# A change to a kernel

A Trainium2 kernel in Tile. Each change is traced through the code before it is run; then its result is given, and at the end why.

## The inputs

From the reference program:

~~~python
D_MODEL = 1024
BATCH = 1
SEQ = 128
DEPTH = 2
DEC_BATCH = 1
DEC_SEQ = 512
PAST_LEN = 128
GRID_W = 64
POS_BASE = 10000.0
EPS = 1e-6
N_MOD = 9
D_FF = 2816
N_HEADS_A = 16
HEAD_DIM_A = 64
D_INNER_A = N_HEADS_A * HEAD_DIM_A
N_GROUPS_A = 2
D_STATE = 128
CONV_A = 5
SSD_CHUNK = 128
D_XBC = D_INNER_A + 2 * N_GROUPS_A * D_STATE
POOL_WINDOWS = (2, 4, 8, 16)
N_POOL_GROUPS = len(POOL_WINDOWS)
POOL_GROUP_DIM = 128
D_POOL = N_POOL_GROUPS * POOL_GROUP_DIM
D_IN_EVEN = D_INNER_A + D_XBC + 2 * N_HEADS_A + D_POOL
D_OUT_EVEN = D_INNER_A + D_POOL
N_HEADS_C = 8
MLP_CHUNK = 128
D_C = 1024
HEAD_DIM_C = D_C // N_HEADS_C
D_D = 1024
CONV_D = 31
D_IN_ODD = 2 * D_C + 2 * D_D
D_OUT_ODD = D_C + D_D
N_EVEN = (DEPTH + 1) // 2
N_ODD = DEPTH // 2
kernel_name = 'hybrid_ssd_pool_gmlp_conformer_diffusion_step'
_first_inputs = setup_inputs
_narrow_inputs = setup_inputs
~~~

The reference program's inputs, by name, type and shape:

~~~text
x_prompt: float32 [1, 128, 1024]
x_sample: float32 [1, 512, 1024]
c: float32 [1, 1024]
state_ssd: float32 [1, 1, 2, 16, 64, 128]
c_ctx: float32 [1024]
w_mod: float32 [2, 1024, 9216]
b_mod: float32 [2, 9216]
norm_g: float32 [2, 3, 1024]
ffn_w_gate: float32 [2, 2, 1024, 2816]
ffn_w_up: float32 [2, 2, 1024, 2816]
ffn_w_down: float32 [2, 2, 2816, 1024]
ev_w_in: float32 [1, 1024, 3104]
ev_conv_w: float32 [1, 5, 1536]
ev_conv_b: float32 [1, 1536]
ev_dt_bias: float32 [1, 2, 16]
ev_a_log: float32 [1, 2, 16]
ev_d_skip: float32 [1, 16]
ev_ssd_norm_g: float32 [1, 1024]
ev_pool_w: float32 [1, 4, 128, 128]
ev_pool_scale: float32 [1, 512]
ev_w_out: float32 [1, 1536, 1024]
od_w_in: float32 [1, 1024, 4096]
od_v_ln_g: float32 [1, 1024]
od_v_ln_b: float32 [1, 1024]
od_sp_w: float32 [1, 8, 128, 128]
od_sp_b: float32 [1, 8, 128]
od_dw_w: float32 [1, 31, 1024]
od_dw_b: float32 [1, 1024]
od_cn_g: float32 [1, 1024]
od_cn_b: float32 [1, 1024]
od_w_out: float32 [1, 2048, 1024]
final_norm_g: float32 [1024]
~~~

## The kernel

This version passes the check below. Parts that the changes do not touch are left out, as marked.

~~~python
from contextlib import ExitStack
import numpy as np
import concourse.bass as bass
import concourse.bacc as bacc
import concourse.tile as tile
from concourse import mybir
from concourse.bass_utils import run_bass_kernel_spmd
F32 = mybir.dt.float32
F32R = mybir.dt.float32r
AF = mybir.ActivationFunctionType
ALU = mybir.AluOpType
PSUM = bass.MemoryType.PSUM
P = 128
D = 1024
KC = 8
T = 640
TH = 320
NP_TOK = 128
NCH = 5
DFF = 2816
NJ = 22
DEPTH = 2
# ... lines 23 to 31 stand in the diff
CONV_A = 5
CONV_D = 31
A, B = 0, 1
SL = (slice(0, TH), slice(TH, T))
SEGS = (((0, 128, 1), (128, 320, 0)), ((320, 640, 0),))
CV = {}
_o = 0
for _n, _w in (("b_mod", 2 * 72), ("norm_g", 2 * 3 * 8), ("final_g", 8), ("ev_cw", 5 * 12), ("ev_cb", 12),
               ("ssd_g", 8), ("pool_s", 4), ("dskip", 8), ("dw_w", 31 * 8), ("dw_b", 8), ("cn_g", 8),
               ("cn_b", 8), ("vln_g", 8), ("vln_b", 8)):
# ... lines 42 to 44 left out
def build(tc, ap):
    nc = tc.nc
    V, S, TE, G = nc.vector, nc.scalar, nc.tensor, nc.gpsimd
    ctx = ExitStack()
    with ctx:
        ctx.enter_context(tc.manual_schedule(engines={mybir.EngineType.PE}))
        cpool = ctx.enter_context(tc.tile_pool(name="consts", bufs=1))
        wpool = ctx.enter_context(tc.tile_pool(name="weights", bufs=1))
        spool = ctx.enter_context(tc.tile_pool(name="slabs", bufs=24))
        tpool = ctx.enter_context(tc.tile_pool(name="temps", bufs=8))
        pspool = ctx.enter_context(tc.tile_pool(name="psum", bufs=8, space=PSUM))
        state = {"pool": None, "ctx": None, "raw": None}
        uid = [0]
        def nm(p):
            uid[0] += 1
            return f"{p}_{uid[0]}"
# ... lines 61 to 73 stand in the diff
            return tpool.tile([P, cols], dt, tag="t", name=nm("tmp"))
        def psum(cols=512):
            return pspool.tile([P, cols], F32, tag="ps", name=nm("ps"))
        cv = cpool.tile([P, NCV], F32, name="cv")
        cst = cpool.tile([P, 3, P], F32, name="cst")
# ... lines 79 to 84 stand in the diff
        G.memset(ones_1, 1.0)
        G.memset(eps_t, EPS)
        def cvc(name, i):
            o = CV[name] + i
            return cv[:, o:o + 1]
        units = {}
        plan = []
        def add_unit(key, src, n, m):
            units[key] = (src, n, m)
            plan.append(key)
        for L in range(DEPTH):
            def ffn_units(f):
                for gi, (j0, j1) in enumerate(GROUPS):
# ... lines 98 to 111 left out
            else:
# ... lines 113 to 115 left out
                for q in range(2):
                    for kp in range(4):
                        add_unit(("ov", q, kp), ap["wov"][q, kp], 2, 512)
                for j in range(8):
                    add_unit(("ou", j), ap["woi"][j], 8, 128)
                for m in range(8):
                    add_unit(("ooc", m), ap["woo"][m, :, 0:8 * P], 8, 128)
                for m in range(8):
                    add_unit(("ood", m), ap["woo"][m, :, 8 * P:16 * P], 8, 128)
            ffn_units(1)
        loaded = {}
        wpos = [0]
# ... lines 128 to 141 stand in the diff
                wpos[0] += 1
        index = {k: i for i, k in enumerate(plan)}
        def W(key):
            prefetch(index[key] + LOOK)
            return loaded[key]
        mst = {}
        def open_mod():
            mst["ctx"] = ExitStack()
            mst["pool"] = mst["ctx"].enter_context(tc.tile_pool(name=nm("modw"), bufs=1, side="right",
                                                                reuse_waits="tile"))
            mst["crow"] = [mst["pool"].tile([P, D], F32, tag=f"crow{i}", name=nm("crow")) for i in range(2)]
            for i, t in enumerate(mst["crow"]):
                nc.scalar.dma_start(out=t, in_=ap["cc"][i].partition_broadcast(P))
                S.activation(out=t, in_=t, func=AF.Silu)
        def close_mod():
            mst["ctx"].close()
        def mod_items():
            for L in range(DEPTH):
                for idxs in ((0, 1), (2,), (3, 4), (5,), (6, 7), (8,)):
                    if L == 0 and idxs == (0, 1):
                        continue
                    for c in range(KC):
                        for idx in idxs:
                            yield L, idx, c
# ... lines 166 to 172 stand in the diff
                V.tensor_tensor_reduce(out=junk, in0=w, in1=mst["crow"][cond], scale=1.0,
                                       scalar=cvc("b_mod", L * 72 + idx * KC + c), op0=ALU.mult, op1=ALU.add,
                                       accum_out=mod[:, L, idx, c, cond:cond + 1])
            m = mod[:, L, idx, c, :]
            if idx in (1, 4, 7):
                V.tensor_scalar(out=m, in0=m, scalar1=1.0, scalar2=cvc("norm_g", (L * 3 + idx // 3) * 8 + c),
                                op0=ALU.add, op1=ALU.mult)
            elif idx in (2, 8):
                V.tensor_scalar(out=m, in0=m, scalar1=0.5, scalar2=None, op0=ALU.mult)
            done.add((L, idx, c))
        def pump(n):
            for _ in range(n):
                it = next(items, None)
# ... lines 186 to 194 left out
        acc = [None, None]
        def stats(H, src):
            sq = tmp()
            S.activation(out=sq, in_=src, func=AF.Square)
            if acc[H] is None:
                acc[H] = sq
            else:
                V.tensor_add(acc[H], acc[H], sq)
        def finish(H):
            ps = psum()
            TE.matmul(ps[:, :TH], lhsT=ones_d, rhs=acc[H], start=True, stop=True)
            rs = tmp()
            S.activation(out=rs, in_=ps[:, :TH], func=AF.Sqrt, bias=eps_t)
            V.reciprocal(rs, rs)
            acc[H] = None
            return rs
# ... lines 211 to 213 left out
        def apply_mod(H, c, rs, L, isc, ish, hnh, hnl):
            t = tmp()
            o = SL[H].start
            for (a, b, cond) in SEGS[H]:
                V.scalar_tensor_tensor(out=t[:, a - o:b - o], in0=x[c][:, a:b], scalar=mcol(L, isc, c, cond),
                                       in1=rs[:, a - o:b - o], op0=ALU.mult, op1=ALU.mult)
                S.activation(out=hnh[c][:, a:b], in_=t[:, a - o:b - o], func=AF.Identity,
                             bias=mcol(L, ish, c, cond))
                V.scalar_tensor_tensor(out=hnl[c][:, a:b], in0=t[:, a - o:b - o], scalar=mcol(L, ish, c, cond),
                                       in1=hnh[c][:, a:b], op0=ALU.add, op1=ALU.subtract)
        def mm3(ps, wh, wl, xh, xl, start, stop):
            TE.matmul(ps, lhsT=wh, rhs=xh, start=start, stop=False)
            TE.matmul(ps, lhsT=wh, rhs=xl, start=False, stop=False)
            TE.matmul(ps, lhsT=wl, rhs=xh, start=False, stop=stop)
        def run_units(H, keys, hnh, hnl, kouter=False, mid=None):
            pss = []
            ws = []
            for key in keys:
                ws.append(W(key))
                pss.append(psum())
# ... lines 234 to 240 stand in the diff
                        one(i, k)
                    if mid and k in mid:
                        mid[k]()
            else:
                for i in range(len(keys)):
                    for k in range(8):
                        one(i, k)
            return pss
        def x_update(H, m, ps, L, gidx):
            o = SL[H].start
            for (a, b, cond) in SEGS[H]:
                V.scalar_tensor_tensor(out=x[m][:, a:b], in0=ps[:, a - o:b - o], scalar=mcol(L, gidx, m, cond),
                                       in1=x[m][:, a:b], op0=ALU.mult, op1=ALU.add)
        def out_task(H, m, key, sh, sl, L, gidx, last):
            wh, wl = W(key)
# ... lines 256 to 262 stand in the diff
        def out_phase(keys, sh, sl, L, gidx, last, nxt=None, lag=3):
            if not last:
                for m in range(8):
                    for H in (A, B):
                        out_task(H, m, keys[m], sh, sl, L, gidx, False)
                return None
            seq = []
            for i in range(8 + lag):
                if i < 8:
                    seq.append((A, i))
                if i >= lag:
                    seq.append((B, i - lag))
# ... lines 275 to 300 stand in the diff
        def startup(keys):
            sctx = ExitStack()
            sp = sctx.enter_context(tc.tile_pool(name="startup", bufs=1, side="right"))
            ccol = sp.tile([P, 2 * KC], F32, name="ccol")
            nc.scalar.dma_start(out=ccol, in_=ap["ccol"])
# ... lines 306 to 333 left out
            def block(b):
# ... lines 335 to 343 left out
                for q in range(4):
                    TE.matmul(pt[:, 2 * q:2 * q + 2], lhsT=r[:, q * P:(q + 1) * P], rhs=msel, start=True, stop=True)
                for q in range(2):
                    c = 2 * b + q
                    V.tensor_scalar(out=mod[:, 0, 0, c, :], in0=pt[:, 2 * q:2 * q + 2], scalar1=cvc("b_mod", c),
                                    scalar2=None, op0=ALU.add)
                    m = mod[:, 0, 1, c, :]
                    V.tensor_scalar(out=m, in0=pt[:, 4 + 2 * q:6 + 2 * q], scalar1=cvc("b_mod", KC + c), scalar2=1.0,
                                    op0=ALU.add, op1=ALU.add)
                    V.tensor_scalar(out=m, in0=m, scalar1=cvc("norm_g", c), scalar2=None, op0=ALU.mult)
            rs = {}
            rs[A] = finish(A)
            rs[B] = finish(B)
            hnh = [slab(F32R) for _ in range(KC)]
# ... lines 358 to 373 stand in the diff
            isc, ish, ig = (1, 0, 2) if f == 0 else (7, 6, 8)
            keys = [[("g", L, f, j), ("u", L, f, j)] for j in range(NJ)]
            hh, hl = {}, {}
            def post(H, j, pg, pu):
                if j not in hh:
                    hh[j] = slab(F32R, "p")
                    hl[j] = slab(F32R, "p")
                sg = tmp()
                S.activation(out=sg, in_=pg[:, :TH], func=AF.Silu)
                V.tensor_mul(sg, sg, pu[:, :TH])
# ... lines 384 to 390 stand in the diff
                for H in (A, B):
                    pu, = run_units(H, keys[1][1:], hnh, hnl)
# ... lines 393 to 399 stand in the diff
                post(A, 1, pa[2], pa[3])
                pb = run_units(B, keys[0] + keys[1], hnh, hnl, kouter=True)
                post(B, 0, pb[0], pb[1])
                post(B, 1, pb[2], pb[3])
            for gi, (j0, j1) in enumerate(GROUPS):
                for j in range(max(j0, 2), j1):
                    for H in (A, B):
                        pg, pu = run_units(H, keys[j], hnh, hnl)
                        post(H, j, pg, pu)
                    pump(3 if (L, f) == (0, 0) else 2)
                if gi < len(GROUPS) - 1:
# ... lines 411 to 413 left out
            def last(nxt):
                j0, j1 = GROUPS[-1]
                out_phase([("d", L, f, len(GROUPS) - 1, m) for m in range(8)], [hh[j] for j in range(j0, j1)],
                          [hl[j] for j in range(j0, j1)], L, ig, True, nxt)
            return last
        def c5(t):
            return t.rearrange("p (c t) -> p c t", t=P)
        def psum5():
            return ((psum(), 0, 3), (psum(), 3, 5))
        def ps5_at(ps, c, rows=slice(0, P)):
            t, c0, _ = ps[0] if c < 3 else ps[1]
            return t[rows, (c - c0) * P:(c - c0 + 1) * P]
        def even(prev):
            first = [("ei", "dt"), ("ei", 0), ("ei", 1), ("ei", 2)]
# ... lines 428 to 434 stand in the diff
            def pad_tile(n, zeros):
                t = ph.tile([P, n], F32, tag="s", name=nm("pad"))
                for a, b in zeros:
                    G.memset(t[:, a:b], 0.0)
                return t
            def fill(H, ps, pad, p0, s0):
                o = SL[H].start
                for (a, b, cond) in SEGS[H]:
                    d = a + p0 if cond == 1 else a - P + s0
                    S.copy(pad[:, d:d + b - a], ps[:, a - o:b - o])
# ... lines 445 to 448 left out
            def conv_post(H, u, ps):
# ... lines 450 to 454 left out
                pad = pads.pop(u)
                ci = u + 8 if u < 4 else u - 4
                ac = ph.tile([P, 642], F32, tag="s", name=nm("cacc"))
# ... lines 458 to 471 left out
            def pool_post(H, u, ps):
# ... lines 473 to 478 left out
                pad = pads.pop(u)
                cur = pad
                lo, hi = 0, 664
                sh = 1
                for step in range(g + 1):
                    nx = ph.tile([P, 664], F32, tag="s", name=nm("pl"))
                    if step == 0:
                        V.tensor_add(nx[:, 1:664], pad[:, 0:663], pad[:, 1:664])
                        lo, hi = 1, 664
                    else:
                        V.tensor_add(nx[:, lo + sh:hi - sh], cur[:, lo:hi - 2 * sh], cur[:, lo + 2 * sh:hi])
                        lo, hi = lo + sh, hi - sh
# ... lines 491 to 498 left out
            def pool_mm(g):
                yph[g] = slab(F32R)
                ypl[g] = slab(F32R)
                for H in (A, B):
                    ps = psum()
                    TE.matmul(ps[:, :TH], lhsT=poolw[:, g, :], rhs=pooled[g][:, SL[H]], start=True, stop=True)
                    t = tmp()
                    S.activation(out=t, in_=ps[:, :TH], func=AF.Copy, scale=cvc("pool_s", g))
                    split(t, yph[g][:, SL[H]], ypl[g][:, SL[H]])
# ... lines 508 to 522 left out
            wst = big("wst", [P, NCH, 32])
# ... lines 524 to 526 left out
            def dt_chain():
                ps = psum()
                pv = ps[:, :160].rearrange("p (c h) -> p c h", h=32)
# ... lines 530 to 534 left out
                bias = hrow[:, 0:1, :].to_broadcast([P, NCH, 32])
# ... lines 536 to 548 left out
            def cum_chain():
# ... lines 550 to 558 left out
                pv = pc[:, :160].rearrange("p (c h) -> p c h", h=32)
# ... lines 560 to 580 left out
            def b_chain(g):
                ps = psum5()
                for c in range(NCH):
                    TE.matmul(ps5_at(ps, c), lhsT=bc[g][:, c * P:(c + 1) * P], rhs=ident, start=True, stop=True)
                btok[g] = slab(F32, "p")
                for t, c0, c1 in ps:
                    S.copy(btok[g][:, c0 * P:c1 * P], t[:, :(c1 - c0) * P])
            def score_chain(g):
                ps = psum5()
                for c in range(NCH):
                    TE.matmul(ps5_at(ps, c), lhsT=bc[g][:, c * P:(c + 1) * P], rhs=bc[2 + g][:, c * P:(c + 1) * P],
                              start=True, stop=True)
                sle[g], sge[g] = slab(F32, "p"), slab(F32, "p")
                for t, c0, c1 in ps:
                    n = c1 - c0
                    for dst, tri in ((sle[g], tri_le), (sge[g], tri_ge)):
                        V.tensor_mul(c5(dst)[:, c0:c1, :], c5(t[:, :n * P]),
                                     tri[:, None, :].to_broadcast([P, n, P]))
            dt_post(A, pa[0])
            for i in range(3):
                conv_post(A, i, pa[1 + i])
            pb = run_units(B, first, hnh, hnl, kouter=True)
            dt_post(B, pb[0])
# ... lines 604 to 610 stand in the diff
                    conv_post(H, u, ps)
                if u in side:
                    side[u]()
            def z_task(H, j):
                def f():
# ... lines 616 to 622 stand in the diff
                    ps, = run_units(H, [("ei", 20 + g)], hnh, hnl)
                    pool_post(H, 20 + g, ps)
                return f
            fillers = [z_task(H, j) for j in range(8) for H in (A, B)]
            fillers += [pool_task(H, g) for g in range(4) for H in (A, B)]
            def fill_one():
                if fillers:
                    fillers.pop(0)()
            xt, hf, hb, yps = {}, {}, {}, {}
            def tr_part(j):
                hf[j], hb[j] = slab(F32, "p"), slab(F32, "p")
                nc.sync.dma_start(out=hf[j][:, P:2 * P], in_=ap["st"][0, :, j * P:(j + 1) * P])
                nc.sync.dma_start(out=hb[j][:, 4 * P:5 * P], in_=ap["st"][1, :, j * P:(j + 1) * P])
                ps = psum5()
                for c in range(NCH):
                    TE.matmul(ps5_at(ps, c), lhsT=xs[j][:, c * P:(c + 1) * P], rhs=ident, start=True, stop=True)
# ... lines 639 to 653 stand in the diff
                                  rhs=xw[:, c * P:(c + 1) * P], start=True, stop=True)
                    pst.append(p)
                fin = ph.tile([P, 2, P], F32, tag="fin", name=nm("fin"), bufs=1)
                for d in range(2):
                    S.copy(fin[:, d, :], pst[d][:, 0:P])
                nc.sync.dma_start(out=ap["ns"][:, :, j * P:(j + 1) * P].rearrange("d n q -> n d q"), in_=fin)
                for i in range(3):
                    for e in range(2):
# ... lines 662 to 664 left out
                        V.scalar_tensor_tensor(out=c5(hf[j])[:, c + 1, q], in0=c5(hf[j])[:, c, q],
# ... lines 666 to 672 left out
            def head_part(h):
# ... lines 674 to 693 left out
                for c in range(NCH):
                    S.activation(out=c5(Gm)[:, c, :], in_=c5(sge[g])[:, c, :], func=AF.Copy,
                                 scale=dt[:, c, 16 + h:17 + h])
# ... lines 697 to 701 left out
            def y_part(j):
                yp = psum5()
                for c in range(NCH):
                    for w in range(3 if c > 0 else 1):
                        for e in range(2):
                            q = slice(e * 64, e * 64 + 64)
                            Gm, ctf, ctb = heads[2 * j + e]
                            l, r = ((xt[j], Gm), (hf[j], ctf), (hb[j], ctb))[w]
                            TE.matmul(ps5_at(yp, c, q), lhsT=c5(l)[:, c, q], rhs=c5(r)[:, c, :],
                                      start=(w == 0), stop=(w == 2 or c == 0))
                for t, c0, c1 in yp:
                    sl = slice(c0 * P, c1 * P)
                    V.scalar_tensor_tensor(out=xs[j][:, sl], in0=xs[j][:, sl], scalar=cvc("dskip", j),
                                           in1=t[:, :(c1 - c0) * P], op0=ALU.mult, op1=ALU.add)
                    V.tensor_mul(z[j][:, sl], z[j][:, sl], xs[j][:, sl])
# ... lines 717 to 731 stand in the diff
                if j < 7:
                    st_part(j + 1)
                    if j == 3:
# ... lines 735 to 748 stand in the diff
            yah, yal = [], []
            for j in range(8):
                yah.append(slab(F32R, "p"))
                yal.append(slab(F32R, "p"))
            for H in (A, B):
                for j in range(8):
                    t = tmp()
                    V.scalar_tensor_tensor(out=t, in0=z[j][:, SL[H]], scalar=cvc("ssd_g", j), in1=rs_y[H],
                                           op0=ALU.mult, op1=ALU.mult)
                    split(t, yah[j][:, SL[H]], yal[j][:, SL[H]])
            def last(nxt):
                out_phase([("eoa", m) for m in range(8)], yah, yal, 0, 5, True, nxt)
            return last
        def odd(prev):
            first = [("oga", 0), ("ogg", 0), ("oga", 1), ("ogg", 1)]
# ... lines 764 to 807 stand in the diff
                    for a, b in ((0, 15), (143, 158), (670, 685)):
                        G.memset(t[:, a:b], 0.0)
                    pads[j] = t
                sg = tmp()
                S.activation(out=sg, in_=pgg[:, :TH], func=AF.Sigmoid)
                o = SL[H].start
# ... lines 814 to 821 stand in the diff
            glu_post(B, 0, pb[0], pb[1])
            glu_post(B, 1, pb[2], pb[3])
            for j in range(2, 8):
# ... lines 825 to 831 stand in the diff
                          start=True, stop=True)
                for h in range(4 * hh, 4 * hh + 4):
                    V.scalar_tensor_tensor(out=spb[:, h, :], in0=ps[:, (h % 4) * P:(h % 4 + 1) * P],
                                           scalar=cvc("vln_b", h), in1=spb[:, h, :], op0=ALU.mult, op1=ALU.add)
            for q in range(2):
                pv = [psum() for _ in range(NCH)]
                for kp in range(4):
                    wh, wl = W(("ov", q, kp))
                    for kk in range(2):
# ... lines 841 to 856 stand in the diff
                V.tensor_scalar(out=vbig[:, c, :], in0=vbig[:, c, :], scalar1=vmv[:, c, 0:1], scalar2=vrs[:, c, :],
# ... lines 858 to 917 stand in the diff
        pv = ffn(0, 0, None)
        pv = even(pv)
        pv = ffn(0, 1, pv)
# ... lines 921 to 934 stand in the diff
    return np.ascontiguousarray(a.reshape(-1, P).T)
def constants():
    f = np.float32
    eye = np.eye(P, dtype=f)
# ... lines 939 to 942 left out
    quarter = D // 4
    freqs = np.exp((f(-np.log(10000.0)) * np.arange(quarter, dtype=f) / f(quarter)).astype(f)).astype(f)
    ar = np.arange(8, dtype=f)[:, None] * freqs
    ac = np.arange(GRID_W, dtype=f)[:, None] * freqs
# ... lines 947 to 951 left out
    for gi, win in enumerate(POOL_WINDOWS):
        for o, n in ((0, NP_TOK), (NP_TOK, T - NP_TOK)):
            t = np.arange(n)
            lo = np.clip(t - win // 2, 0, n)
            hi = np.clip(t - win // 2 + win, 0, n)
# ... lines 957 to 961 left out
    return dict(cst=cst, sel=sel, msel=msel, posr=posr, posc=posc, pinv=pinv)
def layout(i):
# ... lines 964 to 966 left out
    xt = np.concatenate([i["x_prompt"][0], i["x_sample"][0]], axis=0).T
# ... lines 968 to 1014 left out
~~~

## The check

Each version is built for the chip and then run in the instruction-level simulator with its race detector on. The run must end, and the outputs must be finite and agree with the reference within bounds. A version can fail by a data race, a semaphore race, a deadlock, NaN or inf, wrong values, a read of memory that it has not written, or a refusal by the build. The simulator fills memory that was never written with NaN and refuses most reads of bytes that still belong to an earlier tile. Tile gives a tile its slot at its first write; tiles of one tag take their slots in the order in which the code first writes them, while other ready work may be reordered; a deadlock over slots is found when the kernel is built. The race detector takes semaphore waits and drains, with what follows from them, as order. Queue order serves between TensorE's matmuls and transposes, except in the row-tile case below; on another engine it does not order a compute instruction's write after an earlier compute instruction's read, whatever the distance. It also counts as data races, when nothing orders them, two engines on one PSUM bank and 32-partition quadrant, reads included; two matmuls from different row tiles of one tiling mode into one bank and quadrant; and two Pool instructions in which different Q7 cores both read or both write the same 16 partitions, the cores being counted from each operand's start partition. A wait on an engine's compute instruction covers its earlier compute instructions. Most reads of SBUF or PSUM bytes last written under another tensor's name are refused, padding included.

## Change 1, to the kernel above

~~~diff
--- before.py
+++ after.py
@@ -23,9 +23,16 @@
 NMOD = 9
 NH = 16
 EPS = 1e-6
-WB = 11
+WB = 9
+S_UNITS = 5
+DB = 8
 RB = 3
 PE_TAPS = 4
+XW_EARLY = 150
+CONV_LATE = 3000
+CONV_AT = (0, 1, 4, 5, 9, 11, 14, 16)
+SV_LAG = 3
+LN_AT = 11
 GRID_W = 64
 GROUPS = ((0, 8), (8, 15), (15, 22))
 POOL_WINDOWS = (2, 4, 8, 16)
@@ -61,13 +68,17 @@
         def slab(dt=F32, where="s", cols=T):
             pool = spool if where == "s" else state["pool"]
             return pool.tile([P, cols], dt, tag="s", name=nm("slab"))
-        def open_phase(bufs, raw=False):
+        yclose = []
+        def open_phase(bufs, rb):
             state["ctx"] = ExitStack()
             state["pool"] = state["ctx"].enter_context(tc.tile_pool(name=nm("phase"), bufs=bufs, reuse_waits="tile"))
-            state["raw"] = state["pool"] if raw else None
+            state["raw"] = state["pool"]
+            state["rb"] = rb
         def close_phase():
             if state["ctx"] is not None:
                 state["ctx"].close()
+                while yclose:
+                    yclose.pop().close()
                 state["ctx"] = None
                 state["raw"] = None
         def tmp(cols=TH, dt=F32):
@@ -79,6 +90,7 @@
         ident, tri_le, tri_ge = cst[:, 0, :], cst[:, 1, :], cst[:, 2, :]
         ones_d = cpool.tile([P, P], F32, name="ones_d")
         ones_1 = cpool.tile([P, P], F32, name="ones_1")
+        dummy = cpool.tile([P, 1], F32, name="dummy")
         eps_t = cpool.tile([P, 1], F32, name="eps_t")
         mod = cpool.tile([P, DEPTH, NMOD, KC, 2], F32, name="mod")
         G.memset(ones_d, 1.0 / D)
@@ -128,14 +140,28 @@
         LOOK = 2
         def load_unit(key):
             src, n, m = units[key]
-            rp, rtag, rb = (wpool, "w", WB) if state["raw"] is None else (state["raw"], "raw", RB)
+            rp, rtag, rb = (wpool, "w", WB) if state["raw"] is None else (state["raw"], "raw", state["rb"])
             raw = rp.tile([P, n, m], F32, tag=rtag, name=nm("wr"), bufs=rb)
             nc.sync.dma_start(out=raw, in_=src.rearrange("p (n m) -> p n m", m=m))
-            hi = wpool.tile([P, n, m], F32R, tag="w", name=nm("wh"), bufs=WB)
-            lo = wpool.tile([P, n, m], F32R, tag="w", name=nm("wl"), bufs=WB)
-            S.copy(hi, raw)
-            V.tensor_sub(lo, raw, hi)
-            loaded[key] = (hi, lo)
+            kind = key[0]
+            if kind == "d" and not (key[3] == len(GROUPS) - 1 and key[4] < S_UNITS):
+                pool, kw, step = state["pool"], dict(tag="wd", bufs=DB), n
+            elif kind in ("d", "eoa", "ood"):
+                pool, kw, step = (spool if key[-1] < S_UNITS else state["pool"]), dict(tag="s"), 4
+            elif kind in ("eop", "ooc"):
+                pool, kw, step = state["pool"], dict(tag="s"), 4
+            else:
+                pool, kw, step = wpool, dict(tag="w", bufs=WB), n
+            his, los = [], []
+            for k0 in range(0, n, step):
+                k1 = min(n, k0 + step)
+                hi = pool.tile([P, k1 - k0, m], F32R, name=nm("wh"), **kw)
+                lo = pool.tile([P, k1 - k0, m], F32R, name=nm("wl"), **kw)
+                S.copy(hi, raw[:, k0:k1, :])
+                V.tensor_sub(lo, raw[:, k0:k1, :], hi)
+                his += [hi[:, i, :] for i in range(k1 - k0)]
+                los += [lo[:, i, :] for i in range(k1 - k0)]
+            loaded[key] = (his, los)
         def prefetch(i):
             while wpos[0] < len(plan) and wpos[0] <= i:
                 load_unit(plan[wpos[0]])
@@ -166,7 +192,7 @@
         items = mod_items()
         done = set()
         def mod_item(L, idx, c):
-            w = mst["pool"].tile([P, D], F32, tag="wm", name=nm("wm"), bufs=2)
+            w = state["raw"].tile([P, D], F32, tag="raw", name=nm("wm"), bufs=state["rb"])
             nc.sync.dma_start(out=w, in_=ap["wm"][L, idx * KC + c])
             for cond in range(2):
                 junk = mst["pool"].tile([P, D], mybir.dt.bfloat16, tag="junk", name=nm("junk"), bufs=1)
@@ -234,7 +260,7 @@
             def one(i, k):
                 wh, wl = ws[i]
                 m = units[keys[i]][2]
-                mm3(pss[i][:m, :TH], wh[:, k, :], wl[:, k, :], hnh[k][:, SL[H]], hnl[k][:, SL[H]], k == 0, k == 7)
+                mm3(pss[i][:m, :TH], wh[k], wl[k], hnh[k][:, SL[H]], hnl[k][:, SL[H]], k == 0, k == 7)
             if kouter:
                 for k in range(8):
                     for i in range(len(keys)):
@@ -256,7 +282,7 @@
             n = len(sh)
             ps = psum()
             for k in range(n):
-                mm3(ps[:, :TH], wh[:, k, :], wl[:, k, :], sh[k][:, SL[H]], sl[k][:, SL[H]], k == 0, k == n - 1)
+                mm3(ps[:, :TH], wh[k], wl[k], sh[k][:, SL[H]], sl[k][:, SL[H]], k == 0, k == n - 1)
             x_update(H, m, ps, L, gidx)
             if last:
                 stats(H, x[m][:, SL[H]])
@@ -275,26 +301,30 @@
             ra = None
             for (H, m) in seq:
                 out_task(H, m, keys[m], sh, sl, L, gidx, True)
+                if H == A and m == 5:
+                    S.activation(out=dummy, in_=acc[A][:, 0:1], func=AF.Sqrt)
                 if H == B and m == 8 - lag:
                     ra = finish(A)
+                    if nxt:
+                        nxt(A, ra, range(0, 2))
             if nxt:
-                nxt(A, ra)
+                nxt(A, ra, range(2, KC))
         def boundary(first_keys, L, isc, ish, prev):
             need_mod(L, isc)
             need_mod(L, ish)
             hnh = [None] * KC
             hnl = [None] * KC
-            def nxt(H, rs):
-                if H == A:
+            def nxt(H, rs, cs):
+                if cs[0] == 0 and H == A:
                     prefetch(index[first_keys[-1]])
                     for c in range(KC):
                         hnh[c] = slab(F32R)
                         hnl[c] = slab(F32R)
-                for c in range(KC):
+                for c in cs:
                     apply_mod(H, c, rs, L, isc, ish, hnh, hnl)
             prev(nxt)
             def mid():
-                nxt(B, finish(B))
+                nxt(B, finish(B), range(KC))
             pa = run_units(A, first_keys, hnh, hnl, kouter=True, mid={1: mid})
             close_phase()
             return hnh, hnl, pa
@@ -358,16 +388,19 @@
             hnl = [slab(F32R) for _ in range(KC)]
             ws = [W(k) for k in keys]
             pss = {H: [psum() for _ in keys] for H in (A, B)}
+            def main(b):
+                for c in (2 * b, 2 * b + 1):
+                    for H in (A, B):
+                        for (wh, wl), ps in zip(ws, pss[H]):
+                            mm3(ps[:, :TH], wh[c], wl[c], hnh[c][:, SL[H]], hnl[c][:, SL[H]], c == 0, c == 7)
             for b in range(4):
                 block(b)
                 for c in (2 * b, 2 * b + 1):
                     for H in (A, B):
                         apply_mod(H, c, rs[H], 0, 1, 0, hnh, hnl)
-                for c in (2 * b, 2 * b + 1):
-                    for H in (A, B):
-                        for (wh, wl), ps in zip(ws, pss[H]):
-                            mm3(ps[:, :TH], wh[:, c, :], wl[:, c, :], hnh[c][:, SL[H]], hnl[c][:, SL[H]],
-                                c == 0, c == 7)
+                if b > 0:
+                    main(b - 1)
+            main(3)
             sctx.close()
             return hnh, hnl, pss
         def ffn(L, f, prev):
@@ -384,7 +417,7 @@
                 split(sg, hh[j][:, SL[H]], hl[j][:, SL[H]])
             if prev is None:
                 hnh, hnl, pss = startup(keys[0] + keys[1][:1])
-                open_phase(16, raw=True)
+                open_phase(16, RB)
                 open_mod()
                 for H in (A, B):
                     post(H, 0, pss[H][0], pss[H][1])
@@ -393,7 +426,7 @@
                     post(H, 1, pss[H][2], pu)
             else:
                 hnh, hnl, pa = boundary(keys[0] + keys[1], L, isc, ish, prev)
-                open_phase(16, raw=True)
+                open_phase(16, RB)
                 if (L, f) == (0, 1):
                     open_mod()
                 post(A, 0, pa[0], pa[1])
@@ -428,7 +461,7 @@
             hnh, hnl, pa = boundary(first, 0, 4, 3, prev)
             need_mod(0, 8)
             close_mod()
-            open_phase(29)
+            open_phase(30, 2)
             ph = state["pool"]
             def big(name, shape, dt=F32):
                 return ph.tile(shape, dt, tag=name, name=nm(name), bufs=1)
@@ -604,7 +637,7 @@
             for i in range(3):
                 conv_post(B, i, pb[1 + i])
             eop = [("eop", m) for m in range(8)]
-            side = {3: dt_chain, 5: cum_chain, 7: lambda: b_chain(0), 9: lambda: score_chain(0)}
+            side = {3: dt_chain, 7: cum_chain, 8: lambda: b_chain(0), 10: lambda: score_chain(0)}
             for u in range(3, 12):
                 for H in (A, B):
                     ps, = run_units(H, [("ei", u)], hnh, hnl)
@@ -616,7 +649,10 @@
                     ps, = run_units(H, [("ei", 12 + j)], hnh, hnl)
                     if H == A:
                         z[j] = slab(F32, "p")
-                    S.activation(out=z[j][:, SL[H]], in_=ps[:, :TH], func=AF.Silu)
+                    S.copy(z[j][:, SL[H]], ps[:, :TH])
+                    if H == B and j % 2 == 1:
+                        for i in (j - 1, j):
+                            S.activation(out=z[i], in_=z[i], func=AF.Silu)
                 return f
             def pool_task(H, g):
                 def f():
@@ -639,15 +675,22 @@
                 xt[j] = slab(F32, "p")
                 for t, c0, c1 in ps:
                     S.copy(xt[j][:, c0 * P:c1 * P], t[:, :(c1 - c0) * P])
+            xws = {}
+            def xw_part(j):
+                xws[j] = []
+                for d in range(2):
+                    xw = slab(F32, "p")
+                    w = wst[:, :, 16 * d + 2 * j:16 * d + 2 * j + 2]
+                    with tc.high_priority(offset=XW_EARLY):
+                        V.tensor_mul(xw.rearrange("p (c h q) -> p c h q", c=NCH, h=2),
+                                     xt[j].rearrange("p (c h q) -> p c h q", c=NCH, h=2),
+                                     w[:, :, :, None].to_broadcast([P, NCH, 2, 64]))
+                    xws[j].append(xw)
             def st_part(j):
                 g = j // 4
                 pst = []
                 for d, cs in ((0, (0, 1, 2, 3)), (1, (0, 2, 3, 4))):
-                    xw = slab(F32, "p")
-                    w = wst[:, :, 16 * d + 2 * j:16 * d + 2 * j + 2]
-                    V.tensor_mul(xw.rearrange("p (c h q) -> p c h q", c=NCH, h=2),
-                                 xt[j].rearrange("p (c h q) -> p c h q", c=NCH, h=2),
-                                 w[:, :, :, None].to_broadcast([P, NCH, 2, 64]))
+                    xw = xws[j][d]
                     p = psum()
                     for i, c in enumerate(cs):
                         TE.matmul(p[:, i * P:(i + 1) * P], lhsT=btok[g][:, c * P:(c + 1) * P],
@@ -717,15 +760,17 @@
                 for H in (A, B):
                     stats(H, z[j][:, SL[H]])
             tr_part(0)
+            xw_part(0)
             fill_one()
             st_part(0)
             head_part(0)
             fill_one()
             for j in range(8):
                 head_part(2 * j + 1)
-                fill_one()
                 if j < 7:
                     tr_part(j + 1)
+                    xw_part(j + 1)
+                fill_one()
                 if j == 3:
                     b_chain(1)
                 fill_one()
@@ -735,14 +780,11 @@
                         score_chain(1)
                     head_part(2 * j + 2)
                 y_part(j)
-            while len(fillers) > 2:
+            while fillers:
                 fill_one()
             rs_y = [finish(A), finish(B)]
-            for g in range(3):
+            for g in range(4):
                 pool_mm(g)
-            while fillers:
-                fill_one()
-            pool_mm(3)
             eop_tasks = [(H, m) for m in range(8) for H in (A, B)]
             for H, m in eop_tasks:
                 out_task(H, m, eop[m], [yph[g] for g in range(4)], [ypl[g] for g in range(4)], 0, 5, False)
@@ -764,44 +806,46 @@
             hnh, hnl, pa = boundary(first, 1, 4, 3, prev)
             pump(1000)
             close_mod()
-            open_phase(20)
+            open_phase(22, 2)
             ph = state["pool"]
-            def big(name, shape, dt=F32):
-                return ph.tile(shape, dt, tag=name, name=nm(name), bufs=1)
-            vbig = big("vbig", [P, NCH, D])
-            spw = big("spw", [P, 8, P])
-            spb = big("spb", [P, 8, P])
-            vst = big("vst", [P, NCH, 2, 6])
-            vmv = big("vmv", [P, NCH, 2])
+            vctx = ExitStack()
+            vp = vctx.enter_context(tc.tile_pool(name="vpool", bufs=1, side="right", reuse_waits="tile"))
+            vbig = vp.tile([P, NCH, D], F32, name="vbig")
+            spw = vp.tile([P, 8, P], F32, name="spw")
+            spb = vp.tile([P, 8, P], F32, name="spb")
+            vst = vp.tile([P, NCH, 2, 6], F32, name="vst")
+            vmv = vp.tile([P, NCH, 2], F32, name="vmv")
+            vrs = vp.tile([P, NCH, 1], F32, name="vrs")
             nc.scalar.dma_start(out=spw, in_=ap["spw"].rearrange("p (h t) -> p h t", t=P))
             nc.scalar.dma_start(out=spb, in_=ap["spb"][0].rearrange("(h t) -> h t", t=P).partition_broadcast(P))
             pads = {}
             co = {}
-            bg = []
-            def conv_steps(j):
+            def conv(j):
                 pad = pads.pop(j)
+                dg = ph.tile([P, PE_TAPS, P], F32, tag="s", name=nm("diag"))
+                for i in range(PE_TAPS):
+                    S.activation(out=dg[:, i, :], in_=ident, func=AF.Copy, scale=cvc("dw_w", i * 8 + j))
                 ac = ph.tile([P, 655], F32, tag="s", name=nm("cacc"))
-                V.tensor_scalar(out=ac, in0=pad[:, 0:655], scalar1=cvc("dw_w", j), scalar2=cvc("dw_b", j),
-                                op0=ALU.mult, op1=ALU.add)
-                yield
-                for i in range(1, CONV_D - 1):
-                    V.scalar_tensor_tensor(out=ac, in0=pad[:, i:i + 655], scalar=cvc("dw_w", i * 8 + j), in1=ac,
-                                           op0=ALU.mult, op1=ALU.add)
-                    yield
-                co[j] = slab(F32, "p")
-                i = CONV_D - 1
-                for a, b, d in ((0, 128, 0), (128, 640, 15)):
-                    V.scalar_tensor_tensor(out=co[j][:, a:b], in0=pad[:, a + d + i:b + d + i],
-                                           scalar=cvc("dw_w", i * 8 + j), in1=ac[:, a + d:b + d],
-                                           op0=ALU.mult, op1=ALU.add)
-                yield
-            def bgrun(n):
-                while n > 0 and bg:
-                    try:
-                        next(bg[0])
-                        n -= 1
-                    except StopIteration:
-                        bg.pop(0)
+                for q0, q1 in ((0, 328), (328, 655)):
+                    ps = psum()
+                    for i in range(PE_TAPS):
+                        TE.matmul(ps[:, :q1 - q0], lhsT=dg[:, i, :], rhs=pad[:, i + q0:i + q1],
+                                  start=(i == 0), stop=(i == PE_TAPS - 1))
+                    S.activation(out=ac[:, q0:q1], in_=ps[:, :q1 - q0], func=AF.Identity, bias=cvc("dw_b", j))
+                with tc.high_priority(offset=-CONV_LATE):
+                    for i in range(PE_TAPS, CONV_D - 1):
+                        V.scalar_tensor_tensor(out=ac, in0=pad[:, i:i + 655], scalar=cvc("dw_w", i * 8 + j), in1=ac,
+                                               op0=ALU.mult, op1=ALU.add)
+                    co[j] = slab(F32, "p")
+                    i = CONV_D - 1
+                    for a, b, d in ((0, 128, 0), (128, 640, 15)):
+                        V.scalar_tensor_tensor(out=co[j][:, a:b], in0=pad[:, a + d + i:b + d + i],
+                                               scalar=cvc("dw_w", i * 8 + j), in1=ac[:, a + d:b + d],
+                                               op0=ALU.mult, op1=ALU.add)
+            def bg(slot):
+                for j, at in enumerate(CONV_AT):
+                    if at == slot:
+                        conv(j)
             def glu_post(H, j, pga, pgg):
                 if H == A:
                     t = ph.tile([P, 685], F32, tag="s", name=nm("pad"))
@@ -814,8 +858,6 @@
                 for (a, b, cond) in SEGS[H]:
                     d = a + 15 if cond == 1 else a + 30
                     V.tensor_mul(pads[j][:, d:d + b - a], sg[:, a - o:b - o], pga[:, a - o:b - o])
-                if H == B:
-                    bg.append(conv_steps(j))
             glu_post(A, 0, pa[0], pa[1])
             glu_post(A, 1, pa[2], pa[3])
             pb = run_units(B, first, hnh, hnl, kouter=True)
@@ -825,7 +867,8 @@
                 for H in (A, B):
                     pga, pgg = run_units(H, [("oga", j), ("ogg", j)], hnh, hnl)
                     glu_post(H, j, pga, pgg)
-                    bgrun(7)
+                    if H == A:
+                        bg(j - 2)
             for hh in range(2):
                 ps = psum()
                 TE.matmul(ps[:, :512], lhsT=ones_1, rhs=spw[:, 4 * hh:4 * hh + 4, :].rearrange("p h t -> p (h t)"),
@@ -841,16 +884,15 @@
                         k = 2 * kp + kk
                         for c in range(NCH):
                             tk = slice(c * P, (c + 1) * P)
-                            TE.matmul(pv[c], lhsT=hnh[k][:, tk], rhs=wh[:, kk, :], start=(k == 0), stop=False)
-                            TE.matmul(pv[c], lhsT=hnh[k][:, tk], rhs=wl[:, kk, :], start=False, stop=False)
-                            TE.matmul(pv[c], lhsT=hnl[k][:, tk], rhs=wh[:, kk, :], start=False, stop=(k == 7))
-                    bgrun(7)
+                            TE.matmul(pv[c], lhsT=hnh[k][:, tk], rhs=wh[kk], start=(k == 0), stop=False)
+                            TE.matmul(pv[c], lhsT=hnh[k][:, tk], rhs=wl[kk], start=False, stop=False)
+                            TE.matmul(pv[c], lhsT=hnl[k][:, tk], rhs=wh[kk], start=False, stop=(k == 7))
+                    bg(6 + 4 * q + kp)
                 for c in range(NCH):
                     S.activation(out=vbig[:, c, q * 512:(q + 1) * 512], in_=pv[c], func=AF.Gelu_apprx_tanh)
                     V.bn_stats(vst[:, c, q, :], vbig[:, c, q * 512:(q + 1) * 512])
             for c in range(NCH):
                 V.bn_aggr(vmv[:, c, :], vst[:, c, :, :])
-            vrs = big("vrs", [P, NCH, 1])
             S.activation(out=vrs, in_=vmv[:, :, 1:2], func=AF.Sqrt, bias=eps_t)
             V.reciprocal(vrs, vrs)
             for c in range(NCH):
@@ -858,60 +900,69 @@
                                 op0=ALU.subtract, op1=ALU.mult)
             yc = {}
             ych, ycl = [], []
-            prev_u = None
-            def sv(j, us):
+            def sv(j):
                 ps = psum5()
                 for c in range(NCH):
                     TE.matmul(ps5_at(ps, c), lhsT=vbig[:, c, j * P:(j + 1) * P], rhs=spw[:, j, :], start=True, stop=True)
-                yc[j] = slab(F32, "p")
+                u = yc[j]
                 for t, c0, c1 in ps:
                     n = c1 - c0
-                    V.scalar_tensor_tensor(out=c5(yc[j])[:, c0:c1, :], in0=c5(t[:, :n * P]), scalar=cvc("vln_g", j),
+                    w = tmp(n * P) if n * P <= TH else slab(F32, "p")[:, :n * P]
+                    V.scalar_tensor_tensor(out=c5(w), in0=c5(t[:, :n * P]), scalar=cvc("vln_g", j),
                                            in1=spb[:, j:j + 1, :].to_broadcast([P, n, P]), op0=ALU.mult, op1=ALU.add)
-                for H in (A, B):
-                    V.tensor_mul(yc[j][:, SL[H]], yc[j][:, SL[H]], us[H])
+                    V.tensor_mul(u[:, c0 * P:c1 * P], u[:, c0 * P:c1 * P], w)
             for j in range(8):
-                us = []
                 for H in (A, B):
                     pu, = run_units(H, [("ou", j)], hnh, hnl)
-                    u = tmp()
-                    S.activation(out=u, in_=pu[:, :TH], func=AF.Gelu_apprx_tanh)
-                    us.append(u)
-                    bgrun(4)
-                if prev_u is not None:
-                    sv(*prev_u)
-                prev_u = (j, us)
-            sv(*prev_u)
+                    if H == A:
+                        yc[j] = slab(F32, "p")
+                    S.activation(out=yc[j][:, SL[H]], in_=pu[:, :TH], func=AF.Gelu_apprx_tanh)
+                bg(14 + j)
+                if j >= SV_LAG:
+                    sv(j - SV_LAG)
+            for j in range(8 - SV_LAG, 8):
+                sv(j)
             for j in range(8):
                 ych.append(slab(F32R))
                 ycl.append(slab(F32R))
                 split(yc[j], ych[j], ycl[j])
-            for m in range(8):
-                for H in (A, B):
-                    out_task(H, m, ("ooc", m), ych, ycl, 1, 5, False)
-                    bgrun(5)
-            bgrun(1000)
+            vctx.close()
+            yctx = ExitStack()
+            yp = yctx.enter_context(tc.tile_pool(name="ypool", bufs=10, side="right", reuse_waits="tile"))
             ydh, ydl = [], []
             for j in range(8):
-                ydh.append(slab(F32R))
-                ydl.append(slab(F32R))
-            for H in (A, B):
-                s1 = tmp()
-                V.tensor_add(s1, co[0][:, SL[H]], co[1][:, SL[H]])
-                for j in range(2, 8):
-                    V.tensor_add(s1, s1, co[j][:, SL[H]])
-                ps = psum()
-                TE.matmul(ps[:, :TH], lhsT=ones_d, rhs=s1, start=True, stop=True)
+                ydh.append(yp.tile([P, T], F32R, tag="s", name=nm("ydh")))
+                ydl.append(slab(F32R, "p") if j >= 2 else yp.tile([P, T], F32R, tag="s", name=nm("ydl")))
+            pm, pq = {}, {}
+            def ln_sum(H, js):
+                if js[0] == 0:
+                    pm[H] = psum()
+                for j in js:
+                    TE.matmul(pm[H][:, :TH], lhsT=ones_d, rhs=co[j][:, SL[H]], start=(j == 0), stop=(j == 7))
+            def ln_sq(H):
+                pq[H] = psum()
                 for j in range(8):
-                    V.tensor_sub(co[j][:, SL[H]], co[j][:, SL[H]], ps[:, :TH])
-                    stats(H, co[j][:, SL[H]])
-                rs = finish(H)
+                    V.tensor_sub(co[j][:, SL[H]], co[j][:, SL[H]], pm[H][:, :TH])
+                    sq = tmp()
+                    S.activation(out=sq, in_=co[j][:, SL[H]], func=AF.Square)
+                    TE.matmul(pq[H][:, :TH], lhsT=ones_d, rhs=sq, start=(j == 0), stop=(j == 7))
+            def ln_out(H):
+                rs = tmp()
+                S.activation(out=rs, in_=pq[H][:, :TH], func=AF.Sqrt, bias=eps_t)
+                V.reciprocal(rs, rs)
                 for j in range(8):
                     t = tmp()
                     V.scalar_tensor_tensor(out=t, in0=co[j][:, SL[H]], scalar=cvc("cn_g", j), in1=rs,
                                            op0=ALU.mult, op1=ALU.mult)
                     S.activation(out=t, in_=t, func=AF.Silu, bias=cvc("cn_b", j))
                     split(t, ydh[j][:, SL[H]], ydl[j][:, SL[H]])
+            steps = {LN_AT: lambda: (ln_sum(A, range(8)), ln_sum(B, range(8))),
+                     LN_AT + 2: lambda: (ln_sq(A), ln_out(A)), LN_AT + 4: lambda: (ln_sq(B), ln_out(B))}
+            for i in range(16):
+                if i in steps:
+                    steps[i]()
+                out_task((A, B)[i % 2], i // 2, ("ooc", i // 2), ych, ycl, 1, 5, False)
+            yclose.append(yctx)
             def last(nxt):
                 out_phase([("ood", m) for m in range(8)], ydh, ydl, 1, 5, True, nxt)
             return last
@@ -921,14 +972,14 @@
         pv = ffn(1, 0, pv)
         pv = odd(pv)
         pv = ffn(1, 1, pv)
-        def final(H, rs):
-            for c in range(KC):
+        def final(H, rs, cs):
+            for c in cs:
                 t = tmp()
                 V.scalar_tensor_tensor(out=t, in0=x[c][:, SL[H]], scalar=cvc("final_g", c), in1=rs,
                                        op0=ALU.mult, op1=ALU.mult)
                 nc.sync.dma_start(out=ap["yT"][:, c, SL[H]], in_=t)
         pv(final)
-        final(B, finish(B))
+        final(B, finish(B), range(KC))
         close_phase()
 def chunk_cols(a):
     a = np.asarray(a)
~~~

### Trace

1. Hunks in order.
- Constants: `WB` 11→9, new `S_UNITS`, `DB`, `XW_EARLY`, `CONV_LATE`, `CONV_AT`, `SV_LAG`, `LN_AT`.
- `open_phase`: a raw tag in every phase, depth `rb`. `close_phase` also closes `yclose`.
- `dummy` [P,1].
- `load_unit`: split weights go to `wd`, spool `s`, phase `s` or wpool, as per-k lists.
- `mod_item`: reads through `state["raw"]`.
- `run_units`, `out_task`: list indexing.
- `out_phase`, `boundary`: `nxt` in two parts.
- `startup`: matmuls one block later.
- `even`: 30 slabs, chains moved, Silu on z batched, `xw_part` early, fillers drained before `pool_mm`.
- `odd`: 22 slabs, `vpool`/`ypool` on the right, four conv taps on TensorE, `sv` lag 3, layernorm inside the `ooc` tasks.
- `final` takes `cs`.

2. Can `state["raw"].tile` meet None? `close_phase` sets it to None, and `need_mod(0, 8)` and `pump(1000)` run just after a boundary. Layer 0 has 7 indices × 8 = 56 items and layer 1 has 72, 128 in all. `ffn(0,0)` pumps 3 × 20 = 60, so index 8 of layer 0 is done. `ffn(0,1)` and `ffn(1,0)` pump 40 each, giving 140 ≥ 128. The iterator is empty at `pump(1000)`, so both calls create no tile.

3. Space, in bytes per partition. spool 24×2560 = 61440; tpool 8×1280 = 10240; wpool 9×4096 = 36864; constants: cv 580 words 2336 padded, cst 1536, ones 1024, mod 1152, two small ones 64, total 6112. Base 114656.
- ffn: 16×2560 + 3×4096 + 8×4096 = 86016, plus mod pool 8192+2048. Total 210912.
- odd: 22 × 2752 (685 words padded) = 60544, raw 8192, vpool 20480+8192+256+64+32 = 29024. Total 212416.
- The limit is about 208 KiB (about 212,800), so odd fits by about 400 bytes, assuming 32-byte padding. `ypool`, 25600, is smaller than `vpool`.
- even grows by 8192 + 2656 + 32 and loses 8192. Its `big` tiles are partly left out, so no total can be formed.

4. Do nine `w` slots suffice at startup, where raw is None? g0, u0, g1 and u1 leave 8 held; g2's raw takes the ninth and its `hi` waits for g0. The startup matmuls need only g0, u0 and g1, so g0 is released. At a boundary, four first units hold 8 slots and the fifth's `lo` waits for the B run. That run takes four PSUM banks beside `pa`'s four, reusing `finish(B)`'s bank, and needs nothing from the later `post` work. The old raw tile is thus released, and new-phase tiles over it merely wait.

5. Spool under `out_phase`. x holds 8 of 24, leaving 16. Units 0 to 3, four tiles each, fill them; unit 4 is requested at A2. The sequence is A0 A1 A2 A3 B0 A4: B0 frees unit 0 before A4 needs unit 4. At B5, units 0 to 4 are finished and `nxt` takes 16 slabs. In ffn, d0 and d1 are requested at j=21 and wait for hnh/hnl; the j=21 weights are already in wpool, so the matmuls finish. At `eop` 6 and 7, 8 + 8 (yph, ypl) + 8 = 24. `wd` holds three units, 6 of 8. `finish(A)` at B5 follows A7, so acc[A] is complete.

6. Even: phase slots for `xw_part`. The old code had U live, then 3 from `tr_part`, then one xw at a time: U+4 within 29. The new code needs U+5 within 30, the same U, z counted in both. At j=3 `b_chain(1)` adds one in both forms. The `head_part` tiles are as before with one slot more. eoa 5 to 7 take 12 beside yah/yal 16, 28 ≤ 30.

7. Is z multiplied before its Silu? Fillers before `y_part(0)`: z0A, z0B, z1A, z1B; the last emits Silu on z0 and z1. Before `y_part(2)`, z3B has run; before `y_part(6)`, z7B. Every product follows its Silu in program order. `cum_chain` at 7 follows `dt_chain` at 3; bc[0..3] come from units 0 to 3, before 8 and 10.

8. Convolution in odd. The pad's zeros cover 0:15, 143:158 and 670:685, and data fill 15:143 and 158:670, so every column is written. `CONV_AT` uses slot 0 (j=2, pad 0 ready), 4 (j=6, pad 2) and 16 (`ou` j=2). Taps 0 to 3 are on TensorE, widths 328 and 327, each in one bank; 4 to 29 and then 30 are on VectorE, and the bias is added once. ac is written over 0:655 before VectorE reads it. During `ov`, pv holds 5 banks; the conv banks are freed by the ac activations, which depend on earlier chains only.

9. Odd phase slots, tiles in first-write order, 22 available. At `ou` 7: co 8, yc0..6 7, ooc0 4 = 19; ooc1 wants 4, so 23. Deadlock? The last piece needs a yc released. `sv(0)`..`sv(3)` precede it. `split(yc[0], ych[0], ycl[0])` needs spool slots, freed once the `ou` 7 matmuls for A and B run. Their weights were loaded earlier, and their two PSUM banks do not await the new yc7. ych[0] is the next spool tile in order. So yc0..yc3 can go, four slots, covering ooc1's last tile, yc7 and the slab `w` of `sv(4)`. The wait ends, relying on the ready split being taken first.

10. Later: with ooc m, m+1 and m+2, 8+12 = 20. At i=13, `ln_out(A)` takes ydl2..7: co 8, ooc6 and ooc7 8, plus 6 = 22, exactly full, ooc5 having finished at i=11. ood0 and ood1 wait in the two raw slots for ych/ycl; ooc7 was loaded at i=10. `ypool` has 8+2 = 10 tiles for 10 slots.

11. Layernorm: `ln_sum` sums all eight co with 1/1024; the subtraction, square, second sum and rsqrt per H equal the old form. pm and pq are separate banks, read after their stop matmul through tracked dependencies. `sv`: 384 columns use a slab, 256 a `tmp` within 320; the product covers 0:384 and 384:640.

12. Startup: pss takes 6 banks from `main(0)`; the printed `block` uses pt, its other uses being left out, and two banks remain. hnh/hnl of b-1 are written before `main(b-1)`. `dummy` is only written; its read of acc[A] comes after that tile exists. `final` over range(0,2) and range(2,8) covers all c.

13. Weighing: no certain fault is found. The riskiest places are ooc1's wait in step 9, closed by `split(yc[j], ych[j], ycl[j])` after the `ou` 7 matmuls, and odd's spare space of about 400 bytes. The forecast is a pass, with a slot deadlock as the chief alternative and a space refusal second.

Verdict before the run: it passes the check (chance of passing: 77 in 100).

### Result

The version passed the check.

## Why change 1 passed

A near version deadlocked:

~~~text
DeadlockException: Deadlock detected!
Tile slab_928_6312 (needed by I-6313, InstTensorTensor from kernel.py::676) is waiting for a slot of tag 's' of pool 'phase_769' (bufs=28); all of that tag's slots are held by slab_790_5309, slab_792_5319, slab_800_5391, slab_814_5492, slab_822_5564, slab_830_5636, slab_838_5708, slab_853_5814, slab_856_5824, slab_864_5896, slab_872_5968, slab_875_5978, slab_876_5979, slab_884_6053, slab_885_6056, slab_886_6057, slab_889_6067, slab_894_6101, slab_905_6147, slab_906_6148, slab_907_6161, slab_914_6213, slab_915_6214, slab_916_6227, slab_921_6270, slab_922_6272, slab_923_6273, slab_926_6283.
[cut]
~~~

From that version to this one (the hunks that bear on the fault; 10 others are left out):

~~~diff
--- before.py
+++ after.py
@@ -457,5 +462,5 @@
             need_mod(0, 8)
             close_mod()
-            open_phase(28, 2)
+            open_phase(30, 2)
             ph = state["pool"]
             def big(name, shape, dt=F32):
@@ -668,13 +676,20 @@
                 for t, c0, c1 in ps:
                     S.copy(xt[j][:, c0 * P:c1 * P], t[:, :(c1 - c0) * P])
+            xws = {}
+            def xw_part(j):
+                xws[j] = []
+                for d in range(2):
+                    xw = slab(F32, "p")
+                    w = wst[:, :, 16 * d + 2 * j:16 * d + 2 * j + 2]
+                    with tc.high_priority(offset=XW_EARLY):
+                        V.tensor_mul(xw.rearrange("p (c h q) -> p c h q", c=NCH, h=2),
+                                     xt[j].rearrange("p (c h q) -> p c h q", c=NCH, h=2),
+                                     w[:, :, :, None].to_broadcast([P, NCH, 2, 64]))
+                    xws[j].append(xw)
             def st_part(j):
                 g = j // 4
                 pst = []
                 for d, cs in ((0, (0, 1, 2, 3)), (1, (0, 2, 3, 4))):
-                    xw = slab(F32, "p")
-                    w = wst[:, :, 16 * d + 2 * j:16 * d + 2 * j + 2]
-                    V.tensor_mul(xw.rearrange("p (c h q) -> p c h q", c=NCH, h=2),
-                                 xt[j].rearrange("p (c h q) -> p c h q", c=NCH, h=2),
-                                 w[:, :, :, None].to_broadcast([P, NCH, 2, 64]))
+                    xw = xws[j][d]
                     p = psum()
                     for i, c in enumerate(cs):
@@ -746,4 +761,5 @@
                     stats(H, z[j][:, SL[H]])
             tr_part(0)
+            xw_part(0)
             fill_one()
             st_part(0)
@@ -752,7 +768,8 @@
             for j in range(8):
                 head_part(2 * j + 1)
-                fill_one()
                 if j < 7:
                     tr_part(j + 1)
+                    xw_part(j + 1)
+                fill_one()
                 if j == 3:
                     b_chain(1)
~~~

The tight place is the `even` phase pool when `st_part(1)` starts. The near version, with `open_phase(28, 2)`, stopped there. The tile names fit this place: `slab_922`, `slab_923` and `slab_926` are `hf`, `hb` and `xt` of `tr_part(1)`, and `slab_928` is the first `xw` of `st_part(1)`.

The 28 holders are likely:
- eight `xs`
- three `bc`, `bc[0]` being finished
- `btok[0]`, `sle[0]`, `sge[0]`
- `xt`, `hf`, `hb` for j=0 and again for j=1
- `z[0]`, `z[1]`
- six head tiles

`y_part(0)` frees head tiles and the j=0 tiles, but its matmuls stand behind those of `st_part(1)` on the manually scheduled TensorE, and these need `xw`. Hence the cycle, found at build.

The old form needs 28 + 1 = 29 slots, since the second `xw` can follow the first one's matmuls; the older kernel had `open_phase(29)`. This version makes both `xw` first in `xw_part`: 27 held, plus two, plus `z[1]` makes 30, and `open_phase(30, 2)` gives 30. The deciding rule comes from the code's order, Tile's slot rule and the message. Whether 29 would do for the new order is not run.

On a chip. No chip run of this version is shown, and a pass in the simulator leaves that open.

The trace in hindsight. The forecast was right. Step 6 decided it: "U+4 within 29" against "U+5 within 30", which with U = 25 fits the message's 28 holders when `xw` is asked for. Recounted: 128 mod items against 140 pumped, 212416 bytes in `odd`, 22 slots at i=13. The last step ranked the `odd` slot wait and space above the `even` pool, where the near version actually stopped. Step 6 took U from the passing kernel's 29 rather than counting it, since the head and conv tiles are in left-out lines. Step 3 rested on assumed 32-byte padding, step 9 on the ready split being taken, step 12 on unseen uses of banks in `block`. The pass settles the build-time doubts about slots and space.

To carry over. When a change makes tiles earlier that used to take turns in one slot, list what the tag holds at that point, add every new tile, and compare with `bufs`. Check also that the matmuls that free a slot do not stand behind those that need it in the fixed TensorE order.
